# A change to a kernel

A Trainium2 kernel in raw Bass for eight cores. Each change is traced through the code before it is run; then its result is given, and at the end why.

## The inputs

From the reference program:

~~~python
D_MODEL = 1024
BATCH = 1
SEQ = 1024
DEPTH = 1
CHUNK = 64
D_MIX = D_MODEL
D_CONV = D_MIX // 2
CONV_WIDTH = 3
N_HEADS = 8
HEAD_DIM = (D_MIX - D_CONV) // N_HEADS
D_ATTN = N_HEADS * HEAD_DIM
ROT_DIM = HEAD_DIM // 4
ROPE_THETA = 500000.0
IDX_HEADS = 4
IDX_DIM = 64
IDX_ROT_DIM = IDX_DIM // 4
INDEX_TOPK = 256
Q_BLOCK = 128
EPS = 1e-6
SPLIT_SIZES = (
    D_CONV, D_CONV, D_CONV, D_CONV,
    D_ATTN, D_ATTN, D_ATTN, D_ATTN,
    IDX_HEADS * IDX_DIM, IDX_DIM, IDX_HEADS,
)
PROJ_DIM = sum(SPLIT_SIZES)
kernel_name = "hybrid_shortconv_dsa_sandwich"
_drawn_inputs = setup_inputs
def setup_inputs(seed: int = 0) -> dict:
    key = jax.random.key(seed)
    ks = jax.random.split(key, 7)
    x = jax.random.normal(ks[0], (BATCH, SEQ, D_MODEL), jnp.float32)
    norm_pre_g = 1.0 + 0.05 * jax.random.normal(ks[1], (DEPTH, D_MODEL), jnp.float32)
    w_in = jax.random.normal(ks[2], (DEPTH, D_MODEL, PROJ_DIM), jnp.float32) * (D_MODEL ** -0.5)
    conv_w = jax.random.normal(ks[3], (DEPTH, CONV_WIDTH, D_CONV), jnp.float32) * (CONV_WIDTH ** -0.5)
    w_out = jax.random.normal(ks[4], (DEPTH, D_MIX, D_MODEL), jnp.float32) * (D_MIX ** -0.5)
    norm_post_g = 1.0 + 0.05 * jax.random.normal(ks[5], (DEPTH, D_MODEL), jnp.float32)
    return {"x": x, "norm_pre_g": norm_pre_g, "w_in": w_in, "conv_w": conv_w,
            "w_out": w_out, "norm_post_g": norm_post_g}
def setup_inputs(seed=0):
    import zlib
    import numpy as np
    out = dict(_drawn_inputs(seed))
    spreads = {}
    factors = {}
    for name, (base, spread) in spreads.items():
        noise = np.random.default_rng([zlib.crc32(name.encode()), seed]).standard_normal(out[name].shape)
        drawn = base * np.exp(spread * noise) if base else spread * noise
        out[name] = __import__('jax').numpy.asarray(drawn.astype(out[name].dtype))
    for name, factor in factors.items():
        out[name] = (out[name] * factor).astype(out[name].dtype)
    return out
~~~

## The kernel

This version passes the check below. Parts that the changes do not touch are left out, as marked.

~~~python
from contextlib import ExitStack
import numpy as np
import concourse.bass as bass
from concourse import mybir
F32 = mybir.dt.float32
F32R = mybir.dt.float32r
BF16 = mybir.dt.bfloat16
I32 = mybir.dt.int32
I16 = mybir.dt.int16
U16 = mybir.dt.uint16
ALU = mybir.AluOpType
ACT = mybir.ActivationFunctionType
CORES = 8
P = 128
SEQ, DM = 1024, 1024
TILES = SEQ // P
KB = DM // P
HALF = 512
CHUNK = 64
TOPK = 256
HEADS, HD = 8, 64
IH = 4
ROT = 16
RH = ROT // 2
DC = 512
CB = DC // P
TAPS = 3
HALO = TAPS - 1
OWN = P + HALO
IQC = IH * HD + IH
PAIRS = HEADS // 2
BIG = 3.0e38
ADMIT, REFUSE = 3.4028235e38, -3.3895314e38
EPS = 1e-6
SCALE = HD ** -0.5
IDX_SCALE = (HD ** -0.5) * (IH ** -0.5)
BITS = 16
RANK0 = 2.0 * TOPK
WARM_UP = 8
K_UNITS = (0, 1, 6, 7)
Q_BLOCK, H_BLOCK, C_BLOCK, ZA_BLOCK, ZC_BLOCK, B_BLOCK = range(6)
BLOCK_COL = {"q": 4 * DC, "h": 0, "c": 2 * DC, "zc": 3 * DC, "b": DC, "za": 7 * DC}
Q_UNITS = tuple(range(2, 6))
V_UNITS = tuple(range(8, 12))
OWN_UNITS = {0: Q_UNITS, **{b: tuple(range(8 + 4 * b, 12 + 4 * b)) for b in range(1, 6)}}
OUT_UNITS = tuple(range(32, 40))
CONV_UNITS = OWN_UNITS[H_BLOCK] + OWN_UNITS[C_BLOCK]
RING = 5
FIRST_TAIL = V_UNITS[-1] + 2
TAIL_PLACES = (6, 3, 4, 0, 1, 2, 5)
FIRST = 2 * P
def steps(text):
    names = [(word.rstrip(".0123456789"), word) for word in text.split()]
    return [(name, *(int(n) for n in word[len(name):].split(".") if n)) for name, word in names]
SP_STEPS = steps("""w13 w14 w15 w16 w17 w18 w19 w20 w21 w22 w23 w24 w25 w26 w27 w28 w29 w30 w31 w32 w33 w34 w35 w36 w37 xr w38 w39""")
PE_STEPS = steps("""W1.0 W1.1 W1.2 W1.3 W2.0 W2.1 W2.2 W2.3 S0 W3.0 S1 W3.1 S2 T0 W3.2 W3.3 S3 T1 O0 W4.0 S4 W4.1 O1 W4.2 T2 W4.3 S5
T3 W5.0 W5.1 T4 O2 W5.2 O3 W5.3 S6 T5 Y S7 O4 T6 F0 O5 F1 T7 F2 O6 F3 O7 F4 F5 F6 F7""")
ACT_STEPS = steps("""v5 v6 v7 h20 h21 h22 h23 h24 h25 h26 e0 e1 h27 t0 e2 ta h28 t1 o0 h29 e3 h30 o1
h31 t2 h32 tc e4 t3 h33 h34 e5 o2 t4 h35 o3 h36 h37 t5 y e6 o4 h38 t6 e7 o5 t7 h39 o6 o7""")
DVE_STEPS = steps("""v5 v6 v7 hx u m0 m1 m2 p0 ga r0 r1 r2 m3 p1 o0 r3 cv o1 m4 p2 gz m5 p3 r4 r5 o2 p4 o3 gb m6 yq p5 y
r6 m7 o4 p6 o5 r7 p7 o6 o7""")
POOL_UNITS = tuple(range(20, 40))
TASKS = {2: ["Q"], 6: ["H11"], 13: ["R4", "R5"], 14: ["R6", "R7"], 16: ["V0", "B"], 18: ["V1"], 20: ["V2"], 23: ["V3"],
         25: ["K0"], 26: ["K1"], 27: ["V4"], 28: ["K2"], 29: ["K3"]}
V_BANK = (0, 1, 2, 3, 4, 5, 6, 7)
IDX_BANKS = (0, 1, 2)
CONV_BANK = {H_BLOCK: 0, C_BLOCK: 4}
LOGITS = [(h, n) for h in range(IH) for n in range(2)]
def build(nc, t_in, out):
    ctx = ExitStack()
    base = [(nc.sbuf_base + 63) // 64 * 64]
    size = {F32: 4, F32R: 4, BF16: 2, I32: 4}
    def place(name, shape, dt, at=None):
        n = (size[dt] * int(np.prod(shape[1:])) + 31) // 32 * 32
        off = base[0] if at is None else at
        if at is None:
            base[0] += n
        assert off + n <= nc.sbuf_usable_end, (name, off, n, nc.sbuf_usable_end)
        return nc.alloc_sbuf_tensor_at(name, shape, dt, offset=off), off, off + n
    def sem(name):
        return ctx.enter_context(nc.semaphore(name))
    with ctx:
        xh, X, _ = place("xh", [P, KB, SEQ], F32R)
        xl, o_xl, x_end = place("xl", [P, KB, SEQ], F32R)
        xraw, _, _ = place("xraw", [P, KB, SEQ], F32, o_xl)
        KH, o_KH, _ = place("KH", [P, PAIRS, SEQ], F32R)
        KL, o_KL, _ = place("KL", [P, PAIRS, SEQ], F32R)
        rotG, _, _ = place("rotG", [P, SEQ], F32, o_KH + (PAIRS - 1) * 4 * SEQ)
        rotX, _, _ = place("rotX", [P, SEQ], F32, o_KH + (PAIRS - 2) * 4 * SEQ)
        Kf, _, _ = place("Kf", [P, PAIRS, SEQ], F32, o_KL)
        sq, _, e = place("sq", [P, 2, SEQ], F32, o_KL)
        diag, _, _ = place("diag", [P, TILES, P], F32, o_KL)
        sqsum, _, e = place("sqsum", [P, SEQ], F32, e)
        xrow, _, e = place("xrow", [P, DM], F32, e)
        VP, o_V, _ = place("VP", [P, TILES, HEADS, 2, HD], F32R)
        wlo, o_wlo, _ = place("wlo", [P, RING, 2 * HALF], F32R)
        wraw, _, _ = place("wraw", [P, RING, 2 * HALF], F32, o_wlo)
        whi, _, _ = place("whi", [P, RING, 2 * HALF], F32R)
        ident, _, _ = place("ident", [P, P], F32)
        ones, _, _ = place("ones", [P, P], F32)
        rbc, o_rbc, _ = place("rbc", [P, SEQ], F32)
        bias, _, _ = place("bias", [P, SEQ], BF16, o_rbc)
        xo, o_xo, _ = place("xo", [P, 2, KB, P], F32R)
        xoh, xol = xo[:, 0, :, :], xo[:, 1, :, :]
        xg, _, _ = place("xg", [P, KB, OWN], F32)
        rotC, o_rot, _ = place("rotC", [P, SEQ], F32)
        rotS, _, _ = place("rotS", [P, SEQ], F32)
        QTh, _, _ = place("QTh", [P, PAIRS, P], F32R)
        QTl, _, _ = place("QTl", [P, PAIRS, P], F32R)
        key, o_key, _ = place("key", [P, SEQ], F32)
        kd, o_kd, _ = place("kd", [P, SEQ], F32)
        halo_row, _, _ = place("halo_row", [P, DM], F32, o_key)
        sqj, _, _ = place("sqj", [P, DM], F32, o_kd)
        x_first, _, _ = place("x_first", [P, SEQ], F32, o_kd)
        kt, _, _ = place("kt", [P, SEQ], I32, o_kd)
        adm2, _, _ = place("adm2", [P, SEQ], F32, o_kd)
# ... lines 117 to 120 left out
        def small(name, n):
            return place(name, [P, n], F32)[0]
        gp = small("gp", KB)
        taps, _, _ = place("taps", [P, CB, TAPS], F32)
# ... lines 125 to 128 left out
        half_rstd, half_rstd2, halo_rstd2 = small("half_rstd", 1), small("half_rstd2", 1), small("halo_rstd2", 1)
# ... lines 130 to 133 left out
        nmax, rsum, rinv = small("nmax", HEADS), small("rsum", HEADS), small("rinv", HEADS)
        sso, stdo, rstdo = small("sso", 4), small("stdo", 1), small("rstdo", 1)
        r1, r2 = small("r1", HEADS * RH), small("r2", HEADS * RH)
        wi2, _, e = place("wi2", [P, KB, P], F32R, o_V)
        kiraw, _, e = place("kiraw", [P, KB, HD], F32, e)
        iqh, o_iqh, e = place("iqh", [P, KB, IQC], F32R, e)
        iql, o_iql, e = place("iql", [P, KB, IQC], F32R, e)
        sq_third, _, _ = place("sq_third", [P, SEQ], F32, o_iqh)
        squares = (sq[:, 0, :], sq[:, 1, :], sq_third[:])
        iqraw, _, _ = place("iqraw", [P, KB, IQC], F32, o_iql)
        kk, o_kk, e = place("kk", [P, SEQ], F32, e)
        assert e <= o_V + (TILES - 1) * 2 * 4 * DC
        ks, _, _ = place("ks", [P, SEQ], F32, o_KL + (PAIRS - 1) * 4 * SEQ)
        kc, _, _ = place("kc", [P, SEQ], F32, o_kd)
        kiH, _, e = place("kiH", [P, SEQ], F32R, o_V)
        rl, _, e = place("rl", [P, 2, HALF], F32, e)
        adm, _, e = place("adm", [P, SEQ], F32, e)
        qiH, _, e = place("qiH", [P, IH, P], F32R, e)
        qiL, _, e = place("qiL", [P, IH, P], F32R, e)
        iq, _, e = place("iq", [P, (IH + 1) * HD], F32, e)
        last_v = o_V + (TILES - 1) * 2 * 4 * DC
        assert e <= o_kk
        qs, _, _ = place("qs", [P, DC], F32, last_v)
        mE, o_mE, o_mC = place("mE", [P, SEQ], F32, o_V + (TILES - 2) * 2 * 4 * DC)
        junk, _, _ = place("junk", [P, SEQ], BF16, o_mE)
        mC, _, _ = place("mC", [P, SEQ], F32, o_mC)
        Pr, o_Pr, e = place("Pr", [P, 2, SEQ], F32, X)
        PT, o_PT, e = place("PT", [P, 2, TILES, 2, P], F32R, e)
        hT, _, e = place("hT", [P, CB, OWN], F32, e)
        u, _, e = place("u", [P, CB, OWN], F32, e)
        cv, _, e = place("cv", [P, CB, P], F32, e)
        cv1, _, e = place("cv1", [P, CB, P], F32, e)
        cv2, _, e = place("cv2", [P, CB, P], F32, e)
        tz, _, e = place("tz", [P, DC], F32, e)
        gz, _, e = place("gz", [P, DC], F32, e)
        ga, _, e = place("ga", [P, DC], F32, e)
        yc, _, e = place("yc", [P, CB, P], F32, e)
        yf, _, e = place("yf", [P, PAIRS, P], F32, e)
        other, _, e = place("other", [P, 2, P], F32, e)
        yTh, _, e = place("yTh", [P, KB, P], F32R, e)
        yTl, _, e = place("yTl", [P, KB, P], F32R, e)
        assert e <= x_end
        oS, _, e = place("oS", [P, DM], F32, o_Pr)
        sqo, _, e = place("sqo", [P, DM], F32, e)
        xr, _, _ = place("xr", [P, DM], F32, o_xo)
        gP, _, _ = place("gP", [P, DM], F32, o_xo + 4 * DM)
        banks = ctx.enter_context(nc.psum_tensor("banks", [P, 8, HALF], F32))
        pb = [banks[:, b, :] for b in range(8)]
        names = """gp_loaded tables_loaded xo_loaded halo_loaded own_loaded adm_loaded adm2_loaded taps_loaded xr_loaded gP_loaded
            ki_swapped stored consts_ready ident_ready x_hi x_lo wi_hi wi_lo iqw_hi iqw_lo
            w_hi w_lo xg_ready xo_hi xo_lo squares own_squares sq_step first_hi first_lo std_ready rstd_ready own_rstd
            sums_psum diag_ready rbc_psum rbc_ready ki_psum ki_tmp ki_sum ki_raw ki_rope ki_hi ki_lo iq_psum iq_ready iq_rope qiT_psum qi_hi qi_lo
            logit_psum relu_ready key_step cand_ready below_ready search_step kd_ready sel_step bias_ready
            k_half k_psum k_raw k_gathered k_rope k_hi k_lo own_unit own_psum q_ready q_rope qT_psum qT_hi qT_lo v_psum v_unit v_hi v_lo
            r2_built r2_psum r2_ready h_ready u_ready conv_step tz_ready gated y_conv ga_ready s_psum s_masked p_ready t_psum
            t_hi t_lo p_inv ga_scaled o_psum o_other o_step o_summed y_attn gzT_psum yc_hi yc_lo ya_hi ya_lo out_unit out_psum out_sq out_step out_std out_scaled out_ready""".split()
        S = {n: sem(n) for n in names}
        x_loaded = [sem(f"x_loaded{k}") for k in range(KB)]
        x_first_loaded = [sem(f"x_first_loaded{n}") for n in range(2)]
        ki_w_loaded = [sem(f"ki_w_loaded{a}") for a in range(2)]
        iq_w_loaded = [sem(f"iq_w_loaded{a}") for a in range(2)]
        unit_loaded = [sem(f"unit_loaded{a}") for a in range(len(TAIL_PLACES))]
        k_back = [sem(f"k_back{a}") for a in range(PAIRS)]
        def v_parts(t):
            split = VP[:, t, :, :, :].rearrange("p (g r) s d -> p g (r s) d", r=2)
            return split[:, :, 0:4:3, :], split[:, :, 1:3, :]
        def v_psum(t):
            return pb[V_BANK[t]].rearrange("p (g s d) -> p g s d", s=2, d=HD)
        block = ctx.enter_context(nc.Block())
        def released(n):
            if n in K_UNITS:
                half, second = divmod(K_UNITS.index(n), 2)
                return (S["k_psum"], 4 * half + 4) if second else (S["k_half"], half + 1)
            if n in V_UNITS:
                return (S["v_unit"], n - V_UNITS[0] + 1) if n < V_UNITS[-1] else (S["v_psum"], TILES)
            if n in OUT_UNITS:
                return S["out_unit"], n - OUT_UNITS[0] + 1
            b, j = next((b, us.index(n)) for b, us in OWN_UNITS.items() if n in us)
            return (S["own_unit"], 3 * b + j + 1) if j < 3 else (S["own_psum"], b + 1)
        def place_of(n):
            return n % RING if n < FIRST_TAIL else TAIL_PLACES[(n - FIRST_TAIL) % len(TAIL_PLACES)]
        def unit_raw(n):
            a = place_of(n)
            return wraw[:, a, :] if a < RING else more_raw[a - RING][:]
        def unit_lo(n):
            a = place_of(n)
            return wlo[:, a, :] if a < RING else more_lo[a - RING][:]
        def unit_hi(n):
            a = place_of(n)
            return whi[:, a, :] if a < RING else more_hi[a - RING][:]
        def unit_is_hi(n):
            return S["w_hi"], sum(1 for m in range(n + 1) if m not in CONV_UNITS)
        def unit_is_split(n):
            return S["w_lo"], sum(1 for m in range(n + 1) if m not in CONV_UNITS)
        def unit_arrived(n):
            return unit_loaded[place_of(n)], 16 * sum(1 for m in range(n + 1) if place_of(m) == place_of(n))
        @block.sync
        def _(sp):
            def load_unit(n):
                if place_of(n) >= RING and n < FIRST_TAIL + len(TAIL_PLACES):
                    sp.wait_ge(*((S["bias_ready"], 1) if place_of(n) == RING else (S["k_rope"], 3)))
                elif n >= RING:
                    sp.wait_ge(*released(max(m for m in range(n) if place_of(m) == place_of(n))))
                sp.dma_start(unit_raw(n), t_in["units"][n]).then_inc(unit_loaded[place_of(n)], 16)
            def load_x(k):
                sp.dma_start(xraw[:, k, :], t_in["xT"][k]).then_inc(x_loaded[k], 16)
            with nc.allow_non_contiguous_dma(reason="small tables"):
                sp.dma_start(x_first[:, 0:HALF], t_in["xT"][0][:, 0:HALF]).then_inc(x_first_loaded[0], 16)
                sp.dma_start(gp[:], t_in["gains"]).then_inc(S["gp_loaded"], 16)
                sp.dma_start(kiraw[:, 0:4, :], t_in["w_ki"][:, 0:4, :]).then_inc(ki_w_loaded[0], 16)
                sp.dma_start(x_first[:, HALF:SEQ], t_in["xT"][0][:, HALF:SEQ]).then_inc(x_first_loaded[1], 16)
                load_unit(0)
                for k in (1, 2, 3):
                    load_x(k)
                sp.dma_start(kiraw[:, 4:8, :], t_in["w_ki"][:, 4:8, :]).then_inc(ki_w_loaded[1], 16)
                load_unit(1)
                for k in (4, 5, 6, 7):
                    load_x(k)
                sp.dma_start(xg[:], t_in["own_T"]).then_inc(S["xo_loaded"], 16)
                for a in range(2):
                    sp.dma_start(iqraw[:, 4 * a:4 * a + 4, :], t_in["w_iq"][:, 4 * a:4 * a + 4, :]).then_inc(iq_w_loaded[a], 16)
# ... lines 255 to 270 left out
                def gather_k(b):
                    sp.wait_ge(S["k_raw"], 2 * b + 2)
                    for r in range(2):
                        to, of = 2 * ROT * b + ROT * r, HD * r
                        sp.dma_start(rotG[to:to + ROT, :], Kf[of:of + ROT, b, :]).then_inc(S["k_gathered"], 16)
                        sp.dma_start(rotX[to:to + RH, :], Kf[of + RH:of + ROT, b, :]).then_inc(S["k_gathered"], 16)
                        sp.dma_start(rotX[to + RH:to + ROT, :], Kf[of:of + RH, b, :]).then_inc(S["k_gathered"], 16)
                def scatter_k(b):
                    sp.wait_ge(S["k_rope"], 3)
                    for r in range(2):
                        of, to = 2 * ROT * b + ROT * r, HD * r
                        sp.dma_start(Kf[to:to + ROT, b, :], rotG[of:of + ROT, :]).then_inc(k_back[b], 16)
# ... lines 283 to 305 left out
        def _(pool):
            g = nc.gpsimd
            g.memset(ident[:], 0.0).then_inc(S["ident_ready"], 1)
            g.memset(ones[:], 1.0)
            g.memset(ss[:], 1.0)
            g.memset(eps[:], EPS)
            g.memset(zero[:], 0.0).then_inc(S["consts_ready"], 1)
            pool.wait_ge(S["ident_ready"], 1)
            g.affine_select(out=ident[:], in_=ident[:], compare_op=ALU.not_equal, fill=1.0, base=0,
                            pattern=[[-1, P]], channel_multiplier=1).then_inc(S["ident_ready"], 1)
            def split_unit(n):
                pool.wait_ge(*unit_is_hi(n))
                g.tensor_tensor(unit_lo(n), unit_raw(n), unit_hi(n).bitcast(F32), ALU.subtract).then_inc(S["w_lo"], 1)
            pool.wait_ge(*unit_is_hi(0))
            g.tensor_tensor(wlo[:, 0, FIRST:], wraw[:, 0, FIRST:], whi[:, 0, FIRST:].bitcast(F32), ALU.subtract).then_inc(S["w_lo"], 1)
            split_unit(1)
            pool.wait_ge(S["xo_loaded"], 16)
            pool.wait_ge(S["gp_loaded"], 16)
            g.tensor_tensor(xg[:], xg[:], gp[:].unsqueeze(2).to_broadcast((P, KB, OWN)), ALU.mult).then_inc(S["xg_ready"], 1)
            pool.wait_ge(S["xo_hi"], 1)
            g.tensor_tensor(xol, xg[:, :, HALO:OWN], xoh.bitcast(F32), ALU.subtract).then_inc(S["xo_lo"], 1)
            def rotate_k():
                pool.wait_ge(S["tables_loaded"], 64)
                pool.wait_ge(S["k_gathered"], 16 * 6 * PAIRS)
                g.tensor_tensor(rotX[:], rotX[:], rotS[:], ALU.mult).then_inc(S["k_rope"], 1)
                g.tensor_tensor(rotG[:], rotG[:], rotC[:], ALU.mult).then_inc(S["k_rope"], 1)
                pool.wait_ge(S["k_rope"], 2)
                g.tensor_tensor(rotG[:], rotG[:], rotX[:], ALU.add).then_inc(S["k_rope"], 1)
            def rest_of_k(b):
                pool.wait_ge(S["k_hi"], b + 1)
                g.tensor_tensor(KL[:, b, :], Kf[:, b, :], KH[:, b, :].bitcast(F32), ALU.subtract).then_inc(S["k_lo"], 1)
            for n in range(2, 11):
                split_unit(n)
            split_unit(11)
            rotate_k()
            for b in range(PAIRS):
                rest_of_k(b)
            for n in POOL_UNITS:
                split_unit(n)
        @block.tensor
        def _(pe):
            mm = nc.tensor.matmul
            def three(acc, lh, ll, rh, rl_, first, last):
                mm(acc, lh, rh, start=first, stop=False)
                mm(acc, lh, rl_, start=False, stop=False)
                return mm(acc, ll, rh, start=False, stop=last)
            def k_job(cb, n, k, unit, kk_):
                wh = unit_hi(unit).rearrange("p (k c) -> p k c", k=4)[:, kk_, (cb % 2) * P:(cb % 2 + 1) * P]
                wl = unit_lo(unit).rearrange("p (k c) -> p k c", k=4)[:, kk_, (cb % 2) * P:(cb % 2 + 1) * P]
                cols = slice(n * HALF, (n + 1) * HALF)
                return three(pb[3 + 2 * (cb % 2) + n], wh, wl, xh[:, k, cols], xl[:, k, cols], k == 0, k == KB - 1)
# ... lines 357 to 397 left out
            def own_unit(b, j, bank):
                n = OWN_UNITS[b][j]
                pe.wait_ge(*unit_is_split(n))
                hi, lo = unit_hi(n), unit_lo(n)
                for kk_ in range(2):
                    k = 2 * j + kk_
                    cols = slice(kk_ * HALF, (kk_ + 1) * HALF)
                    i = three(pb[bank], xoh[:, k, :], xol[:, k, :], hi[:, cols], lo[:, cols], k == 0, k == KB - 1)
                i.then_inc(S["own_unit"] if j < 3 else S["own_psum"], 1)
            def conv_unit(b, j):
                n = OWN_UNITS[b][j]
                pe.wait_ge(*unit_arrived(n))
                for k in (2 * j, 2 * j + 1):
                    for cb in range(CB):
                        cols = slice((k % 2) * HALF + cb * P, (k % 2) * HALF + (cb + 1) * P)
                        i = mm(pb[CONV_BANK[b] + cb][:, 0:OWN], unit_raw(n)[:, cols], xg[:, k, :], start=(k == 0), stop=(k == KB - 1))
                i.then_inc(S["own_unit"] if j < 3 else S["own_psum"], 1)
# ... lines 415 to 480 left out
            for kind, *at in PE_STEPS:
# ... lines 482 to 498 left out
                if kind == "S":
# ... lines 500 to 508 left out
                    for n in range(2):
                        cols = slice(n * HALF, (n + 1) * HALF)
                        i = three(pb[b0 + n], QTh[r:r + HD, blk, :], QTl[r:r + HD, blk, :], KH[r:r + HD, blk, cols], KL[r:r + HD, blk, cols], True, True)
                    i.then_inc(S["s_psum"], 1)
                if kind == "T":
                    pe.wait_ge(S["p_ready"], a + 1)
                    if a == 0:
                        pe.wait_ge(S["h_ready"], 1)
                    for hf in range(2):
                        if a >= 1:
                            pe.wait_ge(S["t_lo"], a)
                        for jj in range(4):
                            j = 4 * hf + jj
                            i = nc.tensor.transpose(pb[2 + hf][:, jj * P:(jj + 1) * P], Pr[:, a % 2, j * P:(j + 1) * P], ident[:])
                        i.then_inc(S["t_psum"], 1)
                if kind == "O":
                    pe.wait_ge(S["t_lo"], a + 1)
                    if a % 2:
                        pe.wait_ge(S["o_summed"], a)
                    elif a:
                        pe.wait_ge(S["y_attn"], a // 2)
                    else:
                        pe.wait_ge(S["u_ready"], 1)
                        pe.wait_ge(S["v_lo"], TILES)
                    for j in range(TILES):
                        i = mm(pb[4][:, 0:2 * P], VP[:, j, a, :, :].rearrange("p s d -> p (s d)"),
                               PT[:, a % 2, j, :, :].rearrange("p s r -> p (s r)"), start=(j == 0), stop=(j == TILES - 1))
                    if a % 2:
                        pe.wait_ge(S["ga_scaled"], a + 1)
                        i = nc.tensor.transpose(pb[4][:, 2 * P:3 * P], ga[:, (a // 2) * P:(a // 2 + 1) * P], ident[:])
                    i.then_inc(S["o_psum"], 1)
                if kind == "Y":
                    pe.wait_ge(S["gated"], 3)
                    for b in range(CB):
                        i = nc.tensor.transpose(pb[7][:, b * P:(b + 1) * P], gz[:, b * P:(b + 1) * P], ident[:])
                    i.then_inc(S["gzT_psum"], 1)
                if kind == "F":
                    n = OUT_UNITS[a]
                    if a == 0:
                        pe.wait_ge(S["s_masked"], HEADS - 1)
                    pe.wait_ge(S["yc_lo"] if a < 4 else S["ya_lo"], 1 if a < 4 else a - 3)
                    pe.wait_ge(*unit_is_split(n))
                    for hf in range(2):
# ... lines 552 to 558 left out
        def _(act):
            A = nc.scalar.activation
            def round_unit(n):
                act.wait_ge(*unit_arrived(n))
                A(unit_hi(n), unit_raw(n), ACT.Copy).then_inc(S["w_hi"], 1)
            nc.scalar.preload_act_table(ACT.Sqrt)
            act.wait_ge(S["gp_loaded"], 16)
            def round_ki(a):
                act.wait_ge(ki_w_loaded[a], 16)
                A(wi2[:, 4 * a:4 * a + 4, 0:HD], kiraw[:, 4 * a:4 * a + 4, :], ACT.Copy).then_inc(S["wi_hi"], 1)
# ... lines 569 to 664 left out
            def count(step, src):
                act.wait_ge(S["cand_ready"], step + 1 + (step >= BITS))
                A(junk[:, HALF:SEQ], src, ACT.Sign, scale=-1.0, bias=cand[:], accum_out=below[:]).then_inc(S["below_ready"], 1)
# ... lines 668 to 682 left out
            for kind, *at in ACT_STEPS:
# ... lines 684 to 691 left out
                if kind == "tc":
                    act.wait_ge(S["own_psum"], ZC_BLOCK + 1)
                    act.wait_ge(S["gated"], 1)
                    A(tz[:], pb[7], ACT.Tanh, scale=half_rstd[:]).then_inc(S["tz_ready"], 1)
                if kind == "e":
                    act.wait_ge(S["s_masked"], a + 1)
                    A(Pr[:, a % 2, :], Pr[:, a % 2, :], ACT.Exp, bias=nmax[:, a:a + 1], scale=-1.0, accum_out=rsum[:, a:a + 1]).then_inc(S["p_ready"], 1)
                if kind == "t":
                    if a >= 2:
                        act.wait_ge(S["o_psum"], a - 1)
                    act.wait_ge(S["t_psum"], 2 * a + 2)
                    A(PT[:, a % 2, :, 0, :], banks[:, 2:4, :].rearrange("p b (j s) -> p (b j) s", s=P), ACT.Copy).then_inc(S["t_hi"], 1)
                if kind == "o":
                    r, o = HD * (a % 2), HD * (1 - a % 2)
                    act.wait_ge(S["o_psum"], a + 1)
                    if a >= 2:
                        act.wait_ge(S["o_summed"], a - 1)
                    A(other[r:r + HD, 0, :], pb[4][o:o + HD, 0:P], ACT.Copy).then_inc(S["o_other"], 1)
                if kind == "y":
                    act.wait_ge(S["y_conv"], 1)
                    A(yTh[:, 0:CB, :], yc[:], ACT.Copy).then_inc(S["yc_hi"], 1)
            nc.scalar.preload_act_table(ACT.Sqrt)
            act.wait_ge(S["t_lo"], HEADS)
            act.wait_ge(S["ya_lo"], PAIRS)
            for n in range(2):
                act.wait_ge(S["out_psum"], n + 1)
                A(sqo[:, n * HALF:(n + 1) * HALF], pb[n], ACT.Square, accum_out=sso[:, n:n + 1]).then_inc(S["out_sq"], 1)
            act.wait_ge(S["out_step"], 1)
            A(stdo[:], sso[:, 2:3], ACT.Sqrt, bias=eps[:], scale=1.0 / DM).then_inc(S["out_std"], 1)
            act.wait_ge(S["out_ready"], 2)
            nc.scalar.dma_start(out[:, HALF:DM], oS[:, HALF:DM]).then_inc(S["stored"], 16)
        @block.vector
        def _(dve):
            V = nc.vector
# ... lines 726 to 740 left out
            def rest_of_ki(a):
                dve.wait_ge(S["wi_hi"], a + 1)
                V.tensor_tensor(wi2[:, 4 * a:4 * a + 4, HD:P], kiraw[:, 4 * a:4 * a + 4, :], wi2[:, 4 * a:4 * a + 4, 0:HD].bitcast(F32), ALU.subtract).then_inc(S["wi_lo"], 1)
            def rest_of_x(k, raw, cols):
                return V.scalar_tensor_tensor(xl[:, k, cols], raw, gp[:, k:k + 1], xh[:, k, cols].bitcast(F32), ALU.mult, ALU.subtract)
# ... lines 746 to 791 left out
            def scale_k(j):
                b, n = divmod(j, 2)
                cols = slice(n * HALF, (n + 1) * HALF)
                dve.wait_ge(S["k_psum"], j + 1)
                if j == 0:
                    dve.wait_ge(S["rbc_psum"], 2)
                    dve.wait_ge(S["own_squares"], 2)
                V.tensor_tensor(Kf[:, b, cols], pb[3 + 2 * (b % 2) + n], rbc[:, cols], ALU.mult).then_inc(S["k_raw"], 1)
            def rest_of_v(t):
                hi, lo = v_parts(t)
                dve.wait_ge(S["v_hi"], t + 1)
                for s in range(2):
                    i = V.scalar_tensor_tensor(lo[:, :, s, :], v_psum(t)[:, :, s, :], rstd[:, t:t + 1], hi[:, :, s, :].bitcast(F32), ALU.mult, ALU.subtract)
                i.then_inc(S["v_lo"], 1)
# ... lines 806 to 825 left out
            V.tensor_scalar(r2_diag[:, HALO:OWN], ident[:], own, own, ALU.mult, ALU.mult).then_inc(S["r2_built"], 1)
            V.tensor_scalar(r2_diag[:, 0:HALO], ident[:, 0:HALO], halo_rstd2[:], None, ALU.mult).then_inc(S["r2_built"], 1)
# ... lines 828 to 830 left out
            KEY_STEP = S["key_step"]
# ... lines 832 to 847 left out
            def task(s):
                if s[0] == "R":
                    scale_k(int(s[1:]))
                if s[0] == "V":
                    rest_of_v(int(s[1:]))
                if s[0] == "Q":
                    dve.wait_ge(S["qT_hi"], 1)
                    V.tensor_tensor(QTl[:].rearrange("p b s -> p (b s)"), pb[7], QTh[:].bitcast(F32).rearrange("p b s -> p (b s)"), ALU.subtract).then_inc(S["qT_lo"], 1)
            SM = S["search_step"]
# ... lines 857 to 888 left out
            dve.wait_ge(*last)
            V.tensor_scalar(mE[:], key[:], cand[:], None, ALU.is_equal).then_inc(st, 1)
            dve.wait_ge(st, at + 1)
            V.tensor_tensor_scan(mC[:], mE[:], zero[:].to_broadcast((P, SEQ)), RANK0, ALU.add, ALU.add).then_inc(st, 1)
            dve.wait_ge(st, at + 2)
            dve.wait_ge(S["below_ready"], 2 * BITS + 1)
            V.tensor_scalar(need[:], mC[:, SEQ - 1:SEQ], below[:], 0.5, ALU.add, ALU.mult).then_inc(st, 1)
            dve.wait_ge(st, at + 3)
            V.scalar_tensor_tensor(mE[:], mC[:], need[:], mE[:], ALU.is_le, ALU.mult).then_inc(st, 1)
            dve.wait_ge(st, at + 4)
            V.scalar_tensor_tensor(mE[:], key[:], cand[:], mE[:], ALU.is_le, ALU.subtract).then_inc(st, 1)
            dve.wait_ge(st, at + 5)
            dve.wait_ge(S["adm2_loaded"], 16)
            V.scalar_tensor_tensor(bias[:], mE[:], -BIG, adm2[:], ALU.mult, ALU.min).then_inc(S["bias_ready"], 1)
            CS = S["conv_step"]
            for kind, *at in DVE_STEPS:
                a = at[0] if at else None
                if kind == "v":
                    rest_of_v(a)
                if kind == "hx":
                    dve.wait_ge(S["own_psum"], H_BLOCK + 1)
                    dve.wait_ge(S["r2_ready"], 1)
                    V.tensor_tensor(hT[:], banks[:, 0:CB, 0:OWN], r2b[:].unsqueeze(1).to_broadcast((P, CB, OWN)), ALU.mult).then_inc(S["h_ready"], 1)
                if kind == "u":
                    dve.wait_ge(S["own_psum"], C_BLOCK + 1)
                    dve.wait_ge(S["h_ready"], 1)
                    V.tensor_tensor(u[:], banks[:, CB:2 * CB, 0:OWN], hT[:], ALU.mult).then_inc(S["u_ready"], 1)
                if kind == "cv":
                    dve.wait_ge(S["taps_loaded"], 16)
                    dve.wait_ge(S["u_ready"], 1)
                    for tap, to in ((2, cv), (1, cv1), (0, cv2)):
                        V.tensor_tensor(to[:], u[:, :, tap:tap + P], taps[:, :, tap:tap + 1].to_broadcast((P, CB, P)), ALU.mult).then_inc(CS, 1)
                    dve.wait_ge(CS, 2)
                    V.tensor_tensor(cv[:], cv[:], cv1[:], ALU.add).then_inc(CS, 1)
                    dve.wait_ge(CS, 4)
                    V.tensor_tensor(cv[:], cv[:], cv2[:], ALU.add).then_inc(CS, 1)
                if kind == "ga":
                    dve.wait_ge(S["tz_ready"], 1)
                    V.scalar_tensor_tensor(ga[:], tz[:], 1.0, pb[7], ALU.add, ALU.mult).then_inc(S["gated"], 1)
                    dve.wait_ge(S["gated"], 1)
                    V.tensor_scalar(ga[:], ga[:], half_rstd[:], None, ALU.mult).then_inc(S["ga_ready"], 1)
                if kind == "gz":
                    dve.wait_ge(S["tz_ready"], 2)
                    V.scalar_tensor_tensor(gz[:], tz[:], 1.0, pb[7], ALU.add, ALU.mult).then_inc(S["gated"], 1)
                if kind == "gb":
                    dve.wait_ge(S["own_psum"], B_BLOCK + 1)
                    dve.wait_ge(S["gated"], 2)
                    V.scalar_tensor_tensor(gz[:], pb[7], half_rstd2[:], gz[:], ALU.mult, ALU.mult).then_inc(S["gated"], 1)
                if kind == "m":
                    b0 = 5 * (a % 2)
                    dve.wait_ge(S["s_psum"], a + 1)
                    if a == 0:
                        dve.wait_ge(S["bias_ready"], 1)
                    if a >= 2:
                        dve.wait_ge(S["t_psum"], 2 * (a - 1))
                    V.tensor_tensor_reduce(Pr[:, a % 2, :], banks[:, b0:b0 + 2, :].rearrange("p b s -> p (b s)"), bias[:],
                                           -SCALE, BIG, ALU.add, ALU.min, nmax[:, a:a + 1]).then_inc(S["s_masked"], 1)
                if kind == "r":
                    mine = slice(a * HD, (a + 1) * HD)
                    dve.wait_ge(S["p_ready"], a + 1)
                    V.reciprocal(rinv[:, a:a + 1], rsum[:, a:a + 1]).then_inc(S["p_inv"], 1)
                    dve.wait_ge(S["ga_ready"], 1)
                    dve.wait_ge(S["p_inv"], a + 1)
                    V.tensor_scalar(ga[:, mine], ga[:, mine], rinv[:, a:a + 1], None, ALU.mult).then_inc(S["ga_scaled"], 1)
                if kind == "p":
                    dve.wait_ge(S["t_hi"], a + 1)
                    V.tensor_tensor(PT[:, a % 2, :, 1, :], banks[:, 2:4, :].rearrange("p b (j s) -> p (b j) s", s=P),
                                    PT[:, a % 2, :, 0, :].bitcast(F32), ALU.subtract).then_inc(S["t_lo"], 1)
                if kind == "o":
                    rows = slice(HD * (a % 2), HD * (a % 2) + HD)
                    pair = a // 2
                    dve.wait_ge(S["o_other"], a + 1)
                    V.tensor_tensor(other[rows, 1, :], pb[4][rows, 0:P], other[rows, 0, :], ALU.add).then_inc(S["o_step"], 1)
                    dve.wait_ge(S["o_step"], a + 1)
                    V.tensor_tensor(yf[rows, pair, :], pb[4][rows, P:2 * P], other[rows, 1, :], ALU.add).then_inc(S["o_summed"], 1)
                    if a % 2:
                        dve.wait_ge(S["o_summed"], a + 1)
                        V.tensor_tensor(yf[:, pair, :], yf[:, pair, :], pb[4][:, 2 * P:3 * P], ALU.mult).then_inc(S["y_attn"], 1)
                        dve.wait_ge(S["y_attn"], pair + 1)
                        V.tensor_copy(yTh[:, 4 + pair, :], yf[:, pair, :]).then_inc(S["ya_hi"], 1)
                        dve.wait_ge(S["ya_hi"], pair + 1)
                        V.tensor_tensor(yTl[:, 4 + pair, :], yf[:, pair, :], yTh[:, 4 + pair, :].bitcast(F32), ALU.subtract).then_inc(S["ya_lo"], 1)
                if kind == "yq":
                    dve.wait_ge(S["gzT_psum"], 1)
                    dve.wait_ge(CS, 5)
                    V.tensor_tensor(yc[:].rearrange("p b s -> p (b s)"), pb[7], cv[:].rearrange("p b s -> p (b s)"), ALU.mult).then_inc(S["y_conv"], 1)
                if kind == "y":
                    dve.wait_ge(S["yc_hi"], 1)
                    V.tensor_tensor(yTl[:, 0:CB, :], yc[:], yTh[:, 0:CB, :].bitcast(F32), ALU.subtract).then_inc(S["yc_lo"], 1)
            dve.wait_ge(S["gP_loaded"], 16)
            dve.wait_ge(S["xr_loaded"], 16)
            for n in range(2):
                cols = slice(n * HALF, (n + 1) * HALF)
                dve.wait_ge(S["out_sq"], n + 1)
                if n == 1:
                    V.tensor_tensor(sso[:, 2:3], sso[:, 0:1], sso[:, 1:2], ALU.add).then_inc(S["out_step"], 1)
                V.tensor_tensor(oS[:, cols], pb[n], gP[:, cols], ALU.mult).then_inc(S["out_scaled"], 1)
            dve.wait_ge(S["out_std"], 1)
# ... lines 987 to 989 left out
            for n in range(2):
                cols = slice(n * HALF, (n + 1) * HALF)
                V.scalar_tensor_tensor(oS[:, cols], oS[:, cols], rstdo[:], xr[:, cols], ALU.mult, ALU.add).then_inc(S["out_ready"], 1)
def kernel(x, norm_pre_g, w_in, conv_w, w_out, norm_post_g):
    import concourse.bacc as bacc
# ... lines 995 to 1009 left out
    units = keys[0] + blocks[0] + keys[1] + [u for b in blocks[1:] for u in b]
# ... lines 1011 to 1032 left out
    aps = {n: nc.dram_tensor(n, a.shape, mybir.dt.from_np(a.dtype), kind="ExternalInput").ap() for n, a in maps[0].items()}
    out = nc.dram_tensor("out", (P, DM), F32, kind="ExternalOutput").ap()
# ... lines 1035 to 1038 left out
~~~

## The check

Each version is built for the chip and then run in the instruction-level simulator with its race detector on. The run must end, and the outputs must be finite and agree with the reference within bounds. A version can fail by a data race, a semaphore race, a deadlock, NaN or inf, wrong values, a read of memory that it has not written, or a refusal by the build. The simulator fills memory that was never written with NaN and refuses most reads of bytes that still belong to an earlier tile.

## Change 1, to the kernel above

~~~diff
--- before.py
+++ after.py
@@ -46,22 +46,25 @@
 OUT_UNITS = tuple(range(32, 40))
 CONV_UNITS = OWN_UNITS[H_BLOCK] + OWN_UNITS[C_BLOCK]
 RING = 5
-FIRST_TAIL = V_UNITS[-1] + 2
-TAIL_PLACES = (6, 3, 4, 0, 1, 2, 5)
+FIRST_TAIL = CONV_UNITS[-1] + 1
+CONV_PLACES = (2, 3, 4, 0)
+TAIL_PLACES = (6, 1, 5, 2, 3, 4, 0)
 FIRST = 2 * P
 def steps(text):
     names = [(word.rstrip(".0123456789"), word) for word in text.split()]
     return [(name, *(int(n) for n in word[len(name):].split(".") if n)) for name, word in names]
-SP_STEPS = steps("""w13 w14 w15 w16 w17 w18 w19 w20 w21 w22 w23 w24 w25 w26 w27 w28 w29 w30 w31 w32 w33 w34 w35 w36 w37 xr w38 w39""")
+SP_STEPS = steps("""w13 w20 w14 w15 w16 w17 w18 w19 w21 w22 w23 w24 w25 w26 w27 w28 w29 w30 w31 w32 w33 w34 w35 w36 w37 xr w38 w39""")
 PE_STEPS = steps("""W1.0 W1.1 W1.2 W1.3 W2.0 W2.1 W2.2 W2.3 S0 W3.0 S1 W3.1 S2 T0 W3.2 W3.3 S3 T1 O0 W4.0 S4 W4.1 O1 W4.2 T2 W4.3 S5
 T3 W5.0 W5.1 T4 O2 W5.2 O3 W5.3 S6 T5 Y S7 O4 T6 F0 O5 F1 T7 F2 O6 F3 O7 F4 F5 F6 F7""")
-ACT_STEPS = steps("""v5 v6 v7 h20 h21 h22 h23 h24 h25 h26 e0 e1 h27 t0 e2 ta h28 t1 o0 h29 e3 h30 o1
-h31 t2 h32 tc e4 t3 h33 h34 e5 o2 t4 h35 o3 h36 h37 t5 y e6 o4 h38 t6 e7 o5 t7 h39 o6 o7""")
-DVE_STEPS = steps("""v5 v6 v7 hx u m0 m1 m2 p0 ga r0 r1 r2 m3 p1 o0 r3 cv o1 m4 p2 gz m5 p3 r4 r5 o2 p4 o3 gb m6 yq p5 y
+ACT_STEPS = steps("""v5 v6 v7 h21 h22 h23 h24 h25 h26 e0 e1 h27 t0 e2 ta h28 t1 g0 o0 h29 e3 g1 h30 o1
+h31 t2 g2 h32 tc e4 t3 g3 h33 h34 e5 o2 t4 g4 h35 o3 h36 h37 t5 g5 e6 o4 h38 t6 g6 e7 o5 t7 g7 h39 o6 o7""")
+DVE_STEPS = steps("""v5 v6 v7 hx u m0 m1 m2 p0 ga r0 r1 m3 p1 o0 r2 r3 o1 m4 p2 gz m5 p3 r4 r5 o2 p4 o3 gb m6 p5 yq
 r6 m7 o4 p6 o5 r7 p7 o6 o7""")
 POOL_UNITS = tuple(range(20, 40))
+CONV_AFTER = 27
 TASKS = {2: ["Q"], 6: ["H11"], 13: ["R4", "R5"], 14: ["R6", "R7"], 16: ["V0", "B"], 18: ["V1"], 20: ["V2"], 23: ["V3"],
-         25: ["K0"], 26: ["K1"], 27: ["V4"], 28: ["K2"], 29: ["K3"]}
+         25: ["K0"], 26: ["K1"], 27: ["V4"], 28: ["K2"], 29: ["K3"],
+         30: ["H20"]}
 V_BANK = (0, 1, 2, 3, 4, 5, 6, 7)
 IDX_BANKS = (0, 1, 2)
 CONV_BANK = {H_BLOCK: 0, C_BLOCK: 4}
@@ -95,7 +98,8 @@
         VP, o_V, _ = place("VP", [P, TILES, HEADS, 2, HD], F32R)
         wlo, o_wlo, _ = place("wlo", [P, RING, 2 * HALF], F32R)
         wraw, _, _ = place("wraw", [P, RING, 2 * HALF], F32, o_wlo)
-        whi, _, _ = place("whi", [P, RING, 2 * HALF], F32R)
+        whi, o_whi, _ = place("whi", [P, RING, 2 * HALF], F32R)
+        whi_raw, _, _ = place("whi_raw", [P, RING, 2 * HALF], F32, o_whi)
         ident, _, _ = place("ident", [P, P], F32)
         ones, _, _ = place("ones", [P, P], F32)
         rbc, o_rbc, _ = place("rbc", [P, SEQ], F32)
@@ -167,7 +171,6 @@
         tz, _, e = place("tz", [P, DC], F32, e)
         gz, _, e = place("gz", [P, DC], F32, e)
         ga, _, e = place("ga", [P, DC], F32, e)
-        yc, _, e = place("yc", [P, CB, P], F32, e)
         yf, _, e = place("yf", [P, PAIRS, P], F32, e)
         other, _, e = place("other", [P, 2, P], F32, e)
         yTh, _, e = place("yTh", [P, KB, P], F32R, e)
@@ -185,7 +188,7 @@
             sums_psum diag_ready rbc_psum rbc_ready ki_psum ki_tmp ki_sum ki_raw ki_rope ki_hi ki_lo iq_psum iq_ready iq_rope qiT_psum qi_hi qi_lo
             logit_psum relu_ready key_step cand_ready below_ready search_step kd_ready sel_step bias_ready
             k_half k_psum k_raw k_gathered k_rope k_hi k_lo own_unit own_psum q_ready q_rope qT_psum qT_hi qT_lo v_psum v_unit v_hi v_lo
-            r2_built r2_psum r2_ready h_ready u_ready conv_step tz_ready gated y_conv ga_ready s_psum s_masked p_ready t_psum
+            r2_built r2_psum r2_ready h_ready u_ready conv_step tz_ready gated y_conv s_psum s_masked p_ready t_psum
             t_hi t_lo p_inv ga_scaled o_psum o_other o_step o_summed y_attn gzT_psum yc_hi yc_lo ya_hi ya_lo out_unit out_psum out_sq out_step out_std out_scaled out_ready""".split()
         S = {n: sem(n) for n in names}
         x_loaded = [sem(f"x_loaded{k}") for k in range(KB)]
@@ -193,6 +196,7 @@
         ki_w_loaded = [sem(f"ki_w_loaded{a}") for a in range(2)]
         iq_w_loaded = [sem(f"iq_w_loaded{a}") for a in range(2)]
         unit_loaded = [sem(f"unit_loaded{a}") for a in range(len(TAIL_PLACES))]
+        second_loaded = [sem(f"second_loaded{a}") for a in range(RING)]
         k_back = [sem(f"k_back{a}") for a in range(PAIRS)]
         def v_parts(t):
             split = VP[:, t, :, :, :].rearrange("p (g r) s d -> p g (r s) d", r=2)
@@ -211,9 +215,15 @@
             b, j = next((b, us.index(n)) for b, us in OWN_UNITS.items() if n in us)
             return (S["own_unit"], 3 * b + j + 1) if j < 3 else (S["own_psum"], b + 1)
         def place_of(n):
+            if n in CONV_UNITS:
+                return CONV_PLACES[CONV_UNITS.index(n) // 2]
             return n % RING if n < FIRST_TAIL else TAIL_PLACES[(n - FIRST_TAIL) % len(TAIL_PLACES)]
+        def in_hi_half(n):
+            return n in CONV_UNITS and CONV_UNITS.index(n) % 2 == 1
         def unit_raw(n):
             a = place_of(n)
+            if in_hi_half(n):
+                return whi_raw[:, a, :]
             return wraw[:, a, :] if a < RING else more_raw[a - RING][:]
         def unit_lo(n):
             a = place_of(n)
@@ -226,15 +236,18 @@
         def unit_is_split(n):
             return S["w_lo"], sum(1 for m in range(n + 1) if m not in CONV_UNITS)
         def unit_arrived(n):
-            return unit_loaded[place_of(n)], 16 * sum(1 for m in range(n + 1) if place_of(m) == place_of(n))
+            if in_hi_half(n):
+                return second_loaded[place_of(n)], 16
+            return unit_loaded[place_of(n)], 16 * sum(1 for m in range(n + 1) if place_of(m) == place_of(n) and not in_hi_half(m))
         @block.sync
         def _(sp):
             def load_unit(n):
                 if place_of(n) >= RING and n < FIRST_TAIL + len(TAIL_PLACES):
                     sp.wait_ge(*((S["bias_ready"], 1) if place_of(n) == RING else (S["k_rope"], 3)))
                 elif n >= RING:
-                    sp.wait_ge(*released(max(m for m in range(n) if place_of(m) == place_of(n))))
-                sp.dma_start(unit_raw(n), t_in["units"][n]).then_inc(unit_loaded[place_of(n)], 16)
+                    before = CONV_UNITS[0] if n in CONV_UNITS else n
+                    sp.wait_ge(*released(max(m for m in range(before) if place_of(m) == place_of(n))))
+                sp.dma_start(unit_raw(n), t_in["units"][n]).then_inc(unit_arrived(n)[0], 16)
             def load_x(k):
                 sp.dma_start(xraw[:, k, :], t_in["xT"][k]).then_inc(x_loaded[k], 16)
             with nc.allow_non_contiguous_dma(reason="small tables"):
@@ -340,8 +353,20 @@
             rotate_k()
             for b in range(PAIRS):
                 rest_of_k(b)
+            def convolve():
+                done = S["conv_step"]
+                pool.wait_ge(S["taps_loaded"], 16)
+                pool.wait_ge(S["u_ready"], 1)
+                for tap, to in ((2, cv), (1, cv1), (0, cv2)):
+                    g.tensor_tensor(to[:], u[:, :, tap:tap + P], taps[:, :, tap:tap + 1].to_broadcast((P, CB, P)), ALU.mult).then_inc(done, 1)
+                pool.wait_ge(done, 2)
+                g.tensor_tensor(cv[:], cv[:], cv1[:], ALU.add).then_inc(done, 1)
+                pool.wait_ge(done, 4)
+                g.tensor_tensor(cv[:], cv[:], cv2[:], ALU.add).then_inc(done, 1)
             for n in POOL_UNITS:
                 split_unit(n)
+                if n == CONV_AFTER:
+                    convolve()
         @block.tensor
         def _(pe):
             mm = nc.tensor.matmul
@@ -523,10 +548,8 @@
                         i.then_inc(S["t_psum"], 1)
                 if kind == "O":
                     pe.wait_ge(S["t_lo"], a + 1)
-                    if a % 2:
+                    if a:
                         pe.wait_ge(S["o_summed"], a)
-                    elif a:
-                        pe.wait_ge(S["y_attn"], a // 2)
                     else:
                         pe.wait_ge(S["u_ready"], 1)
                         pe.wait_ge(S["v_lo"], TILES)
@@ -535,6 +558,8 @@
                                PT[:, a % 2, j, :, :].rearrange("p s r -> p (s r)"), start=(j == 0), stop=(j == TILES - 1))
                     if a % 2:
                         pe.wait_ge(S["ga_scaled"], a + 1)
+                        if a > 1:
+                            pe.wait_ge(S["y_attn"], a // 2)
                         i = nc.tensor.transpose(pb[4][:, 2 * P:3 * P], ga[:, (a // 2) * P:(a // 2 + 1) * P], ident[:])
                     i.then_inc(S["o_psum"], 1)
                 if kind == "Y":
@@ -707,9 +732,11 @@
                     if a >= 2:
                         act.wait_ge(S["o_summed"], a - 1)
                     A(other[r:r + HD, 0, :], pb[4][o:o + HD, 0:P], ACT.Copy).then_inc(S["o_other"], 1)
-                if kind == "y":
-                    act.wait_ge(S["y_conv"], 1)
-                    A(yTh[:, 0:CB, :], yc[:], ACT.Copy).then_inc(S["yc_hi"], 1)
+                if kind == "g":
+                    mine = slice(a * HD, (a + 1) * HD)
+                    act.wait_ge(S["gated"], 1)
+                    act.wait_ge(S["p_inv"], 2 * a + 2)
+                    A(ga[:, mine], ga[:, mine], ACT.Copy, scale=rinv[:, a:a + 1]).then_inc(S["ga_scaled"], 1)
             nc.scalar.preload_act_table(ACT.Sqrt)
             act.wait_ge(S["t_lo"], HEADS)
             act.wait_ge(S["ya_lo"], PAIRS)
@@ -900,7 +927,6 @@
             dve.wait_ge(st, at + 5)
             dve.wait_ge(S["adm2_loaded"], 16)
             V.scalar_tensor_tensor(bias[:], mE[:], -BIG, adm2[:], ALU.mult, ALU.min).then_inc(S["bias_ready"], 1)
-            CS = S["conv_step"]
             for kind, *at in DVE_STEPS:
                 a = at[0] if at else None
                 if kind == "v":
@@ -913,20 +939,9 @@
                     dve.wait_ge(S["own_psum"], C_BLOCK + 1)
                     dve.wait_ge(S["h_ready"], 1)
                     V.tensor_tensor(u[:], banks[:, CB:2 * CB, 0:OWN], hT[:], ALU.mult).then_inc(S["u_ready"], 1)
-                if kind == "cv":
-                    dve.wait_ge(S["taps_loaded"], 16)
-                    dve.wait_ge(S["u_ready"], 1)
-                    for tap, to in ((2, cv), (1, cv1), (0, cv2)):
-                        V.tensor_tensor(to[:], u[:, :, tap:tap + P], taps[:, :, tap:tap + 1].to_broadcast((P, CB, P)), ALU.mult).then_inc(CS, 1)
-                    dve.wait_ge(CS, 2)
-                    V.tensor_tensor(cv[:], cv[:], cv1[:], ALU.add).then_inc(CS, 1)
-                    dve.wait_ge(CS, 4)
-                    V.tensor_tensor(cv[:], cv[:], cv2[:], ALU.add).then_inc(CS, 1)
                 if kind == "ga":
                     dve.wait_ge(S["tz_ready"], 1)
                     V.scalar_tensor_tensor(ga[:], tz[:], 1.0, pb[7], ALU.add, ALU.mult).then_inc(S["gated"], 1)
-                    dve.wait_ge(S["gated"], 1)
-                    V.tensor_scalar(ga[:], ga[:], half_rstd[:], None, ALU.mult).then_inc(S["ga_ready"], 1)
                 if kind == "gz":
                     dve.wait_ge(S["tz_ready"], 2)
                     V.scalar_tensor_tensor(gz[:], tz[:], 1.0, pb[7], ALU.add, ALU.mult).then_inc(S["gated"], 1)
@@ -944,12 +959,10 @@
                     V.tensor_tensor_reduce(Pr[:, a % 2, :], banks[:, b0:b0 + 2, :].rearrange("p b s -> p (b s)"), bias[:],
                                            -SCALE, BIG, ALU.add, ALU.min, nmax[:, a:a + 1]).then_inc(S["s_masked"], 1)
                 if kind == "r":
-                    mine = slice(a * HD, (a + 1) * HD)
                     dve.wait_ge(S["p_ready"], a + 1)
                     V.reciprocal(rinv[:, a:a + 1], rsum[:, a:a + 1]).then_inc(S["p_inv"], 1)
-                    dve.wait_ge(S["ga_ready"], 1)
-                    dve.wait_ge(S["p_inv"], a + 1)
-                    V.tensor_scalar(ga[:, mine], ga[:, mine], rinv[:, a:a + 1], None, ALU.mult).then_inc(S["ga_scaled"], 1)
+                    dve.wait_ge(S["p_inv"], 2 * a + 1)
+                    V.tensor_scalar(rinv[:, a:a + 1], rinv[:, a:a + 1], half_rstd[:], None, ALU.mult).then_inc(S["p_inv"], 1)
                 if kind == "p":
                     dve.wait_ge(S["t_hi"], a + 1)
                     V.tensor_tensor(PT[:, a % 2, :, 1, :], banks[:, 2:4, :].rearrange("p b (j s) -> p (b j) s", s=P),
@@ -963,18 +976,20 @@
                     V.tensor_tensor(yf[rows, pair, :], pb[4][rows, P:2 * P], other[rows, 1, :], ALU.add).then_inc(S["o_summed"], 1)
                     if a % 2:
                         dve.wait_ge(S["o_summed"], a + 1)
-                        V.tensor_tensor(yf[:, pair, :], yf[:, pair, :], pb[4][:, 2 * P:3 * P], ALU.mult).then_inc(S["y_attn"], 1)
+                        V.tensor_tensor(yTh[:, 4 + pair, :], yf[:, pair, :], pb[4][:, 2 * P:3 * P], ALU.mult).then_inc(S["ya_hi"], 1)
+                        V.tensor_tensor(pb[4][:, 3 * P:4 * P], yf[:, pair, :], pb[4][:, 2 * P:3 * P], ALU.mult).then_inc(S["y_attn"], 1)
                         dve.wait_ge(S["y_attn"], pair + 1)
-                        V.tensor_copy(yTh[:, 4 + pair, :], yf[:, pair, :]).then_inc(S["ya_hi"], 1)
                         dve.wait_ge(S["ya_hi"], pair + 1)
-                        V.tensor_tensor(yTl[:, 4 + pair, :], yf[:, pair, :], yTh[:, 4 + pair, :].bitcast(F32), ALU.subtract).then_inc(S["ya_lo"], 1)
+                        V.tensor_tensor(yTl[:, 4 + pair, :], pb[4][:, 3 * P:4 * P], yTh[:, 4 + pair, :].bitcast(F32), ALU.subtract).then_inc(S["ya_lo"], 1)
                 if kind == "yq":
                     dve.wait_ge(S["gzT_psum"], 1)
-                    dve.wait_ge(CS, 5)
-                    V.tensor_tensor(yc[:].rearrange("p b s -> p (b s)"), pb[7], cv[:].rearrange("p b s -> p (b s)"), ALU.mult).then_inc(S["y_conv"], 1)
-                if kind == "y":
+                    dve.wait_ge(S["conv_step"], 5)
+                    flat_cv = cv[:].rearrange("p b s -> p (b s)")
+                    V.tensor_tensor(yTh[:, 0:CB, :].rearrange("p b s -> p (b s)"), pb[7], flat_cv, ALU.mult).then_inc(S["yc_hi"], 1)
+                    V.tensor_tensor(pb[7], pb[7], flat_cv, ALU.mult).then_inc(S["y_conv"], 1)
                     dve.wait_ge(S["yc_hi"], 1)
-                    V.tensor_tensor(yTl[:, 0:CB, :], yc[:], yTh[:, 0:CB, :].bitcast(F32), ALU.subtract).then_inc(S["yc_lo"], 1)
+                    dve.wait_ge(S["y_conv"], 1)
+                    V.tensor_tensor(yTl[:, 0:CB, :].rearrange("p b s -> p (b s)"), pb[7], yTh[:, 0:CB, :].bitcast(F32).rearrange("p b s -> p (b s)"), ALU.subtract).then_inc(S["yc_lo"], 1)
             dve.wait_ge(S["gP_loaded"], 16)
             dve.wait_ge(S["xr_loaded"], 16)
             for n in range(2):
~~~

### Trace

1. Hunks in order.
 - Constants: unit places change (FIRST_TAIL 20, CONV_PLACES, TAIL_PLACES). `w20` moves early, ACT drops `h20` and `y` and gains `g0..g7`, DVE drops `cv` and `y` and moves `r2` and `yq`. Task `H20` is added at step 30, with CONV_AFTER = 27.
 - `whi_raw` aliases `whi`; `yc` is removed.
 - Semaphores: `ga_ready` removed, five `second_loaded` added.
 - `place_of`, `in_hi_half`, `unit_raw`, `unit_arrived`, `load_unit`: conv units go in pairs, the second in the hi slot.
 - Pool: `convolve`.
 - PE `O`: waits become `o_summed` and, for odd a > 1, `y_attn` before the transpose.
 - ACT: `g` scales `ga`. DVE: `ga`, `r`, `o` and `yq` are rewritten, with products kept in pb[4][:, 3P:4P] and pb[7].

2. Places by hand. Units 0..11 use n % 5. Pairs: 12,13 in 2; 14,15 in 3; 16,17 in 4; 18,19 in 0. Then 20→6, 21→1, 22→5, 23→2, 24→3, 25→4, 26→0, 27→6, last 39→4. Releases: 12 and 13 wait for unit 7 (`k_psum` 8), 14/15 for unit 8 (`v_unit` 1), 16/17 for 9, 18/19 for 10 (`v_unit` 3), 21 for 11 (`v_psum` 8). Unit 23 waits for 13 (`own_unit` 3+1+1 = 5), 24 for 15 (`own_psum` 2), 25 for 17 (`own_unit` 8), 26 for 19 (`own_psum` 3), 39 for 32 (`out_unit` 1). The later member of each pair is the one waited for, so both slots are free.

3. Arrival counts. Place 2 holds 2, 7, 12, 23 on `unit_loaded[2]`; unit 12 expects 48 and unit 23 expects 64. Unit 13 counts on `second_loaded[2]` at 16. No two unit loads in flight share a semaphore, which closes the mixed-increment question. `whi_raw` is F32, as `wraw` is, and DMA writes it before `conv_unit` reads it.

4. Does `w20` second on SP block something? It waits for `k_rope` 3. Formerly `w13` was in place 6 with that same wait as the first step, so the gathers behind `k_rope` are issued earlier. `w22` waits for `bias_ready`, and everything for the search's `H20` is already issued. No cycle shows.

5. `H20`: the task body is left out. If it counts on `w_hi`, could ACT's `h21` reach 13 first? `h21` follows ACT's last `count`, which comes after step 30, and the queue is strict FIFO. The expected count for 20 is 12 + 1 = 13, consistent. The place of `more_hi[1]` is also left out; its slot's gate is `k_rope` 3, passed by then.

6. Pool `convolve`: SBUF operands only, legal for the engine. The three products give 1, 2, 3; `wait 2` covers cv and cv1, the add gives 4, `wait 4` covers cv2 and the sum, and the last gives 5. `u_ready` and `taps_loaded` waits moved with it. `yq` waits for 5. It follows `split_unit(27)`, whose unit needs only `own_unit` 10, so no cycle.

7. `g` and `r`: `p_inv` takes two per head, so `2a+1` then `2a+2` match (head 0: 1, 2; head 3: 7, 8; head 7: 15, 16). ACT `g0` follows `t1`; DVE `r0` precedes `p1`. `g3` follows `t3`; `r3` precedes `o1`. `g7` follows `t7`; `r7` needs `e7` and comes after DVE `o5`, whose ACT half precedes `t7`. O1 needs `ga_scaled` 2, and `g1` stands before ACT `o1`. Nothing cycles. `half_rstd` multiplies in through rinv, so the value is unchanged.

8. `yq`: PSUM input pb[7] and SBUF `cv`, one PSUM input each. The first op reads pb[7], the second reads the same view and overwrites it in place, and the third waits for both `yc_hi` and `y_conv`. PE writes pb[7] last at `Y`, covered by `gzT_psum`. Values agree with the old `yc`.

9. `O` and the tail of DVE `o` for odd heads. The tail is now:
 `V.tensor_tensor(yTh[...], yf[...], pb[4][:, 2 * P:3 * P], ALU.mult)`,
 `V.tensor_tensor(pb[4][:, 3 * P:4 * P], ...)`, then a read of `pb[4][:, 3 * P:4 * P]`.
 All three come after `o_summed`. PE for even a formerly waited for `y_attn` a//2; now `pe.wait_ge(S["o_summed"], a)` is met before that tail. The matmuls write pb[4][:, 0:2P]: other columns, but the same bank and all quadrants. Is anything else ordering them?

10. a = 2: O2 waits for `t_lo` 3, from `p2`. DVE order is `o1 m4 p2`, so `o1`'s tail is finished. Closed.

11. a = 4: O4 waits for `t_lo` 5, from `p4`, and the order is `p4 o3`, so that does not cover. PE runs `Y` before O4, though, and `Y` waits for `gated` 3, raised by `gb`, which follows `o3`. Closed.

12. a = 6: O6 waits for `t_lo` 7, from `p6`; DVE order is `o4 p6 o5 r7 p7`, so `p6` precedes `o5`. `o_summed` 6 is the second op of `o5`, before its tail. PE's preceding steps are `O5 F1 T7 F2`. T7 waits for `p_ready` 8 and `t_lo` 7; `p_ready` 8 comes from `e7`, behind `m7` and `g6` (`p_inv` 14, from `r6`), all before DVE `o5`. F1 and F2 wait for `yc_lo` and for unit splits. On PE, `y_attn` 3 is awaited only inside O7. Nothing orders O6's matmuls after the tail of `o5`.

13. So O6 may write bank 4 while DVE reads and writes bank 4 on all partitions. The Trainium skill (PSUM, Partial Sum Buffer) says that two engines on one bank and quadrant at once collide, whatever the columns, and that the guard must be by bank. A counter-consideration is distance: F1, T7 and F2 lie between O5 and O6, so real overlap may be rare, but order by distance is not order by semaphore.

14. Odd heads: O3 waits for `o_summed` 3, after `o2`, which follows `o1`'s tail. O7 waits for `o_summed` 7, after `o6`, behind `o5`'s tail. Both are closed.

15. Space: removing `yc` shrinks the region; `whi_raw` is an alias. Semaphores come to about 141 by the printed names, below the 256 on the core, of which some are reserved.

16. Weighing: load places, counts and values all hold. The only unclosed place is O6 against the tail of `o5` in PSUM bank 4, where the removed `y_attn` wait was the ordering line. The forecast is a bank conflict reported as a data race. The doubt is whether disjoint columns, with no likely overlap in time, are reported.

Verdict before the run: it fails with a data race (chance of passing: 36 in 100).

### Result

The version failed with a data race.

~~~text
PsumBankConflict: PSUM bank conflict (core 0): PE WRITE(banks) and the earlier DVE WRITE(banks) both use PSUM bank 4, partitions 0-31, and nothing orders them: the earlier instruction is DVE instruction #291 and engine PE is only synchronized with DVE instructions through #289.
Prior Instruction I-2420 : DVE TensorTensor out=[dt.float32@banks_set+2432:[[4096, 128], [1, 128]]] in=[dt.float32@yf_149_set+256:[[512, 128], [1, 128]], dt.float32@banks_set+2304:[[4096, 128], [1, 128]]] op=AluOpType.mult  update:S[y_attn]++1
Current Instruction I-1400 :  PE Matmult wait:S[o_summed]>=6 out=[dt.float32@banks_set+2048:[[4096, 128], [1, 256]]] in=[dt.float32r@PT_140_set:[[4096, 128], [1, 256]], dt.float32r@VP_61_set+768:[[8192, 128], [1, 128]]] start_tensor_calc=True stop_tensor_calc=False tile_size=(128, 128) tile_position=(0, 0) 
~~~

## Trying a fix

Step 12 found it: #289 is `o5`'s `o_summed` 6, #291 its `y_attn` multiply, against O6's first matmul in bank 4. The next DVE instruction still reads bank 4, so even heads must wait for `ya_lo`, not merely the old `y_attn`.

~~~diff
--- before.py
+++ after.py
@@ -549,6 +549,8 @@
                 if kind == "O":
                     pe.wait_ge(S["t_lo"], a + 1)
-                    if a:
+                    if a % 2:
                         pe.wait_ge(S["o_summed"], a)
+                    elif a:
+                        pe.wait_ge(S["ya_lo"], a // 2)
                     else:
                         pe.wait_ge(S["u_ready"], 1)
~~~

`ya_lo` rises once per pair, on the last bank 4 read of an odd head, so counts 1, 2 and 3 order O2, O4 and O6 after the whole tail. `o5` needs only O5, ACT `o5` and earlier work, so O6's wait closes no cycle. No space or semaphore is added. The remaining risk is a later fault near the output that the first report hid. Chance of passing: 88 in 100.

The patched version passed the check.

The run confirms that waiting for `ya_lo` on even heads removes the conflict without a deadlock, and no second fault showed; the patched version was not run on a chip. It cures the fault: O6 now starts after the tail of `o5`, giving up the early start that the change sought. For O2 and O4 the wait repeats order that steps 10 and 11 found. The printed code shows no other place to mend.

## Why change 1 failed

The rule, from the Trainium skill's PSUM page: two engines must not touch one bank and quadrant at once, even at disjoint columns.

In the first kernel the `y_attn` product was the last access of an odd head's tail to the bank. The even head's wait, `pe.wait_ge(S["y_attn"], a // 2)`, therefore closed the bank.

A chip could be harmed: an overlap in time raises `PSUM_COLLISION`, with wrong reads or dropped writes. How often O6 would overlap the tail was not run.

The trace in hindsight. The forecast of a data race was right. Steps 12 and 13 decided it, and the message confirms them. It also settles the doubt in step 16: disjoint columns, with no likely overlap in time, are reported, because between two engines in PSUM the checker goes by bank and quadrant and by missing order.

A false step: 6, "whose unit needs only `own_unit` 10". `w27` also queues behind `w26`, which waits for `own_psum` 3, and behind `w22`, which waits for `bias_ready`. `split_unit(27)` further needs `h27`, behind `e0 e1`. No cycle follows even so.

Step 5 rested on left-out task and search lines. The patched version keeps them, as it keeps the places, `convolve` and the `g` steps.

To carry over. When intermediate results move into spare columns of a PSUM bank that another engine also writes, find the new last access to that bank and see that the other engine's next access to it is ordered after that one, by its semaphore or by a wait that comes later. Check each loop index separately, because other waits may cover some (here O2 and O4) and miss one (O6).
